# A change to a kernel

A Trainium2 kernel in raw Bass. Each change is traced through the code before it is run; then its result is given, and at the end why.

## The inputs

From the reference program:

~~~python
D_MODEL = 2048
BATCH = 1
SEQ = 512
DEPTH = 1
A_HEADS = 8
A_HEAD_DIM = 64
A_V_DIM = 2 * A_HEAD_DIM
A_WIDTH = A_HEADS * A_V_DIM
B_HEADS = 8
B_Q_LORA = 512
B_KV_LORA = 512
B_NOPE = 128
B_ROPE = 64
B_V_DIM = 128
B_WIDTH = B_HEADS * B_V_DIM
N_BRANCH = 2
ROPE_THETA = 10000.0
NORM_EPS = 1e-6
SUBLN_EPS = 1e-5
Q_BLOCK = 128
A_Q_COLS = A_HEADS * 2 * A_HEAD_DIM
A_K_COLS = A_HEADS * 2 * A_HEAD_DIM
A_V_COLS = A_WIDTH
A_G_COLS = A_WIDTH
B_CQ_COLS = B_Q_LORA
B_CKV_COLS = B_KV_LORA
B_KR_COLS = B_ROPE
B_G_COLS = B_WIDTH
MERGE_COLS = N_BRANCH * D_MODEL
_SIZES = [A_Q_COLS, A_K_COLS, A_V_COLS, A_G_COLS, B_CQ_COLS, B_CKV_COLS, B_KR_COLS, B_G_COLS, MERGE_COLS]
IN_COLS = sum(_SIZES)
SPLIT_POINTS = [int(v) for v in np.cumsum(_SIZES)[:-1]]
kernel_name = "hybrid_diffattn_mla_gated_encoder"
_drawn_inputs = setup_inputs
def setup_inputs(seed: int = 0) -> dict:
    key = jax.random.key(seed)
    ks = jax.random.split(key, 20)
    f32 = jnp.float32
    nrm = lambda k, shape, fan_in: jax.random.normal(k, shape, f32) * (fan_in ** -0.5)
    gain = lambda k, shape: 1.0 + 0.02 * jax.random.normal(k, shape, f32)
    x = jax.random.normal(ks[0], (BATCH, SEQ, D_MODEL), f32)
    offsets = jax.random.randint(ks[1], (BATCH, 1), 0, 1024, dtype=jnp.int32)
    positions = (jnp.arange(SEQ, dtype=jnp.int32)[None, :] + offsets).astype(jnp.int32)
    return {
        "x": x,
        "positions": positions,
        "norm_g": gain(ks[2], (DEPTH, D_MODEL)),
        "w_in": nrm(ks[3], (DEPTH, D_MODEL, IN_COLS), D_MODEL),
        "lam_q1": 0.1 * jax.random.normal(ks[4], (DEPTH, A_HEAD_DIM), f32),
        "lam_k1": 0.1 * jax.random.normal(ks[5], (DEPTH, A_HEAD_DIM), f32),
        "lam_q2": 0.1 * jax.random.normal(ks[6], (DEPTH, A_HEAD_DIM), f32),
        "lam_k2": 0.1 * jax.random.normal(ks[7], (DEPTH, A_HEAD_DIM), f32),
        "a_subln_g": gain(ks[8], (DEPTH, A_V_DIM)),
        "w_oa": nrm(ks[9], (DEPTH, A_WIDTH, D_MODEL), A_WIDTH),
        "q_norm_g": gain(ks[10], (DEPTH, B_Q_LORA)),
        "w_uq": nrm(ks[11], (DEPTH, B_Q_LORA, B_HEADS * (B_NOPE + B_ROPE)), B_Q_LORA),
        "kv_norm_g": gain(ks[12], (DEPTH, B_KV_LORA)),
        "w_ukv": nrm(ks[13], (DEPTH, B_KV_LORA, B_HEADS * (B_NOPE + B_V_DIM)), B_KV_LORA),
        "w_ob": nrm(ks[14], (DEPTH, B_WIDTH, D_MODEL), B_WIDTH),
        "w_out": nrm(ks[15], (DEPTH, D_MODEL, D_MODEL), D_MODEL),
        "final_g": gain(ks[16], (D_MODEL,)),
    }
def setup_inputs(seed=0):
    import zlib
    import numpy as np
    out = dict(_drawn_inputs(seed))
    spreads = {}
    factors = {'norm_g': 5.261,
     'lam_k1': 6.959,
     'lam_q2': 7.335,
     'lam_k2': 2.81,
     'a_subln_g': 8.0,
     'q_norm_g': 8.0,
     'kv_norm_g': 8.0,
     'final_g': 2.904}
    for name, (base, spread) in spreads.items():
        noise = np.random.default_rng([zlib.crc32(name.encode()), seed]).standard_normal(out[name].shape)
        drawn = base * np.exp(spread * noise) if base else spread * noise
        out[name] = __import__('jax').numpy.asarray(drawn.astype(out[name].dtype))
    for name, factor in factors.items():
        out[name] = (out[name] * factor).astype(out[name].dtype)
    return out
~~~

## The kernel

This version passes the check below. Parts that the changes do not touch are left out, as marked.

~~~python
import math
from collections import namedtuple
from contextlib import ExitStack
import concourse.bass as bass
from concourse import mybir
F32 = mybir.dt.float32
F32R = mybir.dt.float32r
I32 = mybir.dt.int32
ALU = mybir.AluOpType
ACT = mybir.ActivationFunctionType
AX_X = mybir.AxisListType.X
P = 128
SEQ, D_MODEL = 512, 2048
TOK = SEQ // P
KT = D_MODEL // P
HEADS = 8
A_DIM, B_NOPE, B_ROPE = 64, 128, 64
# ... lines 18 to 22 left out
B_SCALE = (B_NOPE + B_ROPE) ** -0.5
LAM_INIT = 0.8 - 0.6 * math.exp(-0.3 * 0)
SLOPE0, SLOPE_RATIO = 2.0 ** (-8.0 / HEADS), 2.0 ** (-8.0 / HEADS)
NORM_EPS, SUBLN_EPS = 1e-6, 1e-5
SLOTS = 4
AHEAD = 2
A_STEPS, C_STEPS, B_STEPS = 6, 8, 4
A_READS = 3
A_READ0 = HEADS * A_READS
C0 = HEADS * A_STEPS
KR_STEP, VB_STEP = 2, 4
C_TURN_AT = (4, 4, 5, 5, 8, 9, 10, 11)
C_TURN_BANK = (2, 3, 4, 5, 2, 3, 2, 3)
VB_COPIES = 2 * 4
B_READS = 3
B_READ0 = A_READ0 + 1
B0 = C0 + C_STEPS
Y0 = B0 + B_STEPS * HEADS - 2
Y_UNITS = [(0, 0), (1, 0), (0, 1), (1, 1), (2, 0), (2, 1), (3, 0), (3, 1)]
U_STEPS = 4
Y_STEPS = U_STEPS * len(Y_UNITS)
Y_END = Y0 + Y_STEPS
TURN_AT = {13: (0, 1), 14: (2, 3), 17: (4, 5), 18: (6, 7), 25: (8, 9), 26: (10, 11)}
# ... lines 46 to 51 stand in the diff
OWN_RAW = 4
V_SPLIT = 4
PASSES = [("V0", 0, range(V_SPLIT)), ("V", 0, range(V_SPLIT, HALF_K)), ("V1", 0, range(V_SPLIT))]
PASSES += [(kind, g, range(HALF_K)) for g in range(M_GROUPS) for kind in ("X", "Y")]
L_STEPS = KT // 4
OUT_PASSES = [("C", OUT_G, range(L_STEPS)), ("X", OUT_G, range(HALF_K)), ("Y", OUT_G, range(HALF_K)),
              ("L", OUT_G, range(L_STEPS))]
MID = 512
class MergeStep:
    def __init__(self, n, kind, g, i, first, final, n_sums):
        self.n, self.kind, self.g, self.k = n, kind, g, i
        self.hi = n % M_HI
        self.first, self.final = first, final
        self.sums = n_sums
        self.parts = 3 if kind == "X" else 4
def merge_steps():
    steps, n_sums = [], 0
    for kind, g, ks in PASSES + OUT_PASSES:
        for i in ks:
            n_sums += kind in ("X", "Y")
            steps.append(MergeStep(len(steps), kind, g, i, i == ks[0], i == ks[-1], n_sums))
    n_merge = len(steps) - sum(len(ks) for _, _, ks in OUT_PASSES)
    turn = [0] * M_RAW
    free = [0] * OWN_RAW + [HALF_K + V_SPLIT] * (M_RAW - OWN_RAW)
    for st in steps:
        if st.n == n_merge:
            free = [0] * OWN_RAW + [n_merge + L_STEPS] * (M_RAW - OWN_RAW)
        shared = HALF_K + V_SPLIT <= st.n < n_merge - M_RAW or n_merge + L_STEPS <= st.n < len(steps) - L_STEPS
        slots = range(M_RAW if shared else OWN_RAW)
        if st.n == len(steps) - L_STEPS - 1:
            slots = range(OWN_RAW, M_RAW)
        st.raw = min(slots, key=lambda slot: free[slot])
        turn[st.raw] += 1
        st.landed, st.free_at = 32 * turn[st.raw], free[st.raw]
        free[st.raw] = st.n + 1
        if st.n >= n_merge:
            st.hi = (st.n - n_merge) % M_HI
    steps[-1].hi = M_HI
# ... lines 90 to 92 left out
MID_SPLIT, MID_END = OUT0 + L_STEPS + HALF_K, OUT0 + L_STEPS + 2 * HALF_K
V_STEPS = HALF_K + V_SPLIT
V_HALF = HALF_K - 1
def end_of(kind, g):
    return max(st.n for st in MERGE if st.kind == kind and st.g == g) + 1
FIRST_END = [end_of("X", g) for g in range(M_GROUPS + 1)]
SECOND_END = [end_of("Y", g) for g in range(M_GROUPS + 1)]
SHARED_END = max(st.n for st in MERGE[:N_MERGE] if st.raw >= OWN_RAW) + 1
# ... lines 101 to 103 left out
assert SHARED_END < LATE_AT[0]
# ... lines 105 to 116 left out
def his_by(n):
    return n + 1 + sum(s <= n for s in HALVED)
# ... lines 119 to 122 left out
FINAL_STORES = [(1, "last", slice(3 * SEQ, 4 * SEQ)), (2, "start", slice(0, MID))]
X_PARTS = [(0, slice(0, D_MODEL // 2)), (0, slice(D_MODEL // 2, D_MODEL)), (1, slice(0, D_MODEL // 2)),
           (1, slice(D_MODEL // 2, D_MODEL)), (2, slice(0, D_MODEL)), (3, slice(0, D_MODEL))]
X_SPLIT = 2
X_HOME = [2, 3, 0, 1]
HALF_PIECE = SEQ
class Piece:
    def __init__(self, first, loop=0, stride=0):
        self.first = first
        self.slot = first % SLOTS
        self.n = loop * stride + first
        self.turn = loop * (stride // SLOTS) + first // SLOTS
    def after(self, k):
        return self.n + (k + 1)
Place = namedtuple("Place", "hi lo a21 a22 s12_raw s12_lo s12_hi s34_raw s34_lo s34_hi duos turn")
class Head:
    def __init__(self, h, base, loop=0):
        self.h, self.base, self.loop = h, base, loop
        self.own = (base // A_STEPS) % 2
    def piece(self, s):
        return Piece(self.base + s, self.loop, 2 * A_STEPS)
def pair_of_heads(i):
    return Head(i * 2 + 2, 2 * A_STEPS, i), Head(i * 2 + 3, 3 * A_STEPS, i)
def hybrid_encoder(nc, x, positions, norm_g, w_in, lam_q1, lam_k1, lam_q2, lam_k2, a_subln_g, w_oa,
                   q_norm_g, w_uq, kv_norm_g, w_ukv, w_ob, w_out, final_g, consts, out):
# ... lines 148 to 156 stand in the diff
        h_lo = at("h_lo", 32, [P, KT, SEQ], F32R)
        h_raw = at("h_raw", 32, [P, KT, SEQ])
        spare = at("spare", 0, [P, KT, SEQ])
        h_raw1 = at("h_raw1", 144, [P, KT, HALF_T])
        m_raw = at("m_raw", 64, [P, OWN_RAW, 4 * SEQ])
        m_lo = at("m_lo", 64, [P, OWN_RAW, 4 * SEQ], F32R)
        square_junk = at("square_junk", 96, [P, D_MODEL])
        s12_raw = at("s12_raw", 96, [P, HALF_K, 2, HALF_T])
        s12_lo = at("s12_lo", 96, [P, HALF_K, 2, HALF_T], F32R)
        s12_hi = at("s12_hi", 112, [P, HALF_K, 2, HALF_T], F32R)
        x_tok_in = at("x_tok_in", 128, [P, TOK, D_MODEL])
        s34_hi = at("s34_hi", 128, [P, HALF_K, 2, HALF_T], F32R)
        post_p1 = at("post_p1", 144, [P, 2 * SEQ])
        post_u2 = at("post_u2", 148, [P, 2 * SEQ])
        post_w = at("post_w", 152, [P, 2 * SEQ])
        post_x = at("post_x", 156, [P, 2 * SEQ])
        m_hi = at("m_hi", 160, [P, M_HI, 4 * SEQ], F32R)
        s34_raw = at("s34_raw", 184, [P, HALF_K, 2, HALF_T])
        s34_lo = at("s34_lo", 184, [P, HALF_K, 2, HALF_T], F32R)
        post_z = at("post_z", 200, [P, 2 * SEQ])
        gated = at("gated", 64, [P, 2 * HEADS * SEQ])
        c_tok = at("c_tok", 80, [P, 2, TOK, SEQ])
        dist = at("dist", 88, [P, TOK, SEQ])
        w_raw = at("w_raw", 96, [P, SLOTS, 1024])
        w_lo = at("w_lo", 96, [P, SLOTS, 1024], F32R)
        w_hi = at("w_hi", 112, [P, SLOTS, 1024], F32R)
        c_hi = at("c_hi", 128, [P, 2 * LT, SEQ], F32R)
        rope_n = at("rope_n", 128, [P, SEQ])
        c_lo = at("c_lo", 144, [P, 2 * LT, SEQ], F32R)
# ... lines 186 to 203 stand in the diff
        o_s34_raw = at("o_s34_raw", 176, [P, HALF_K, 2, HALF_T])
        o_s34_lo = at("o_s34_lo", 176, [P, HALF_K, 2, HALF_T], F32R)
# ... lines 206 to 213 stand in the diff
        start = at("start", 96, [P, TOK, SEQ])
        start_y = at("start_y", 104, [P, TOK, SEQ])
        last_x = at("last_x", 32, [P, TOK, SEQ])
        fg = at("fg", 40, [P, D_MODEL])
        kr_sum = at("kr_sum", 160, [P, SEQ])
        q_hl = at("q_hl", 160, [P, 2, SEQ], F32R)
        k_hl = at("k_hl", 164, [P, 2, SEQ], F32R)
        qa = at("qa", 160, [P, 2, SEQ], F32R)
        ka = at("ka", 164, [P, 2, SEQ], F32R)
        ka_lo = at("ka_lo", 198, [P, 2, SEQ], F32R)
        vT = at("vT", 168, [P, SEQ])
        vT_lo = at("vT_lo", 168, [P, SEQ], F32R)
        vT_hi = at("vT_hi", 142, [P, SEQ], F32R)
        vb_raw = at("vb_raw", 168, [P, TOK, P])
        v_hl = at("v_hl", 170, [P, 2, TOK, P], F32R)
        e = at("e", 174, [P, 2, 2, SEQ])
        e_b = at("e_b", 174, [P, 2, SEQ])
        rope_in = at("rope_in", 178, [P, SEQ])
        rope_sw = at("rope_sw", 180, [P, SEQ])
        pt = at("pt", 182, [P, 2, TOK, 2 * P], F32R)
        vb_keep = at("vb_keep", 182, [P, TOK, SEQ])
        oT = at("oT", 190, [P, SEQ])
        eg = at("eg", 192, [P, SEQ])
        cos_t = at("cos_t", 194, [P, SEQ])
        sin_t = at("sin_t", 196, [P, SEQ])
        kr_hi = at("kr_hi", 198, [P, SEQ], F32R)
        kr_lo = at("kr_lo", 200, [P, SEQ], F32R)
        qr_hl = at("qr_hl", 202, [P, SEQ], F32R)
        v_raw = at("v_raw", 202, [P, TOK, P])
        ones_sq = at("ones_sq", 204, [P, P], F32R)
        cst = at("cst", 204.5, [P, P + 2])
        small = at("small", 205.03125, [P, 160])
# ... lines 246 to 252 stand in the diff
        g_q, g_kv = small[:, 16:20], small[:, 20:24]
        g_sub = small[:, 24:25]
        lam = small[:, 25:26]
        ones = small[:, 26:27]
        mhalf = small[:, 27:31]
        pos_q = small[:, 31:35]
        x_ss, x_var, x_rstd = small[:, 35:39], small[:, 39:43], small[:, 43:47]
        mx, nm = small[:, 47:55], small[:, 55:63]
        sums, rs = small[:, 63:71], small[:, 71:79]
        c_ss, c_var, c_rstd = small[:, 99:107], small[:, 107:115], small[:, 139:147]
        f_ss = small[:, 99:115]
        f_sum, f_var, f_rstd = small[:, 115:119], small[:, 119:123], small[:, 123:127]
        lam_s, lam_e = small[:, 127:129], small[:, 129:131]
        half_pi = small[:, 131:132]
        g_sub_raw = small[:, 132:133]
        rs_lam = small[:, 133:135]
        eps_t = small[:, 147:148]
        x_half_ss, x_half_var = small[:, 135:137], small[:, 137:139]
        pos_qi = at("pos_qi", 187.75, [P, TOK], I32)
        duo = [ctx.enter_context(nc.psum_tensor(f"duo{i}", [P, 2 * SEQ], F32)) for i in range(4)]
        bank = [duo[i // 2][:, (i % 2) * SEQ:(i % 2 + 1) * SEQ] for i in range(8)]
        h_place = Place(h_hi, h_lo, h_raw1[:, 0:HALF_K, :], h_raw1[:, HALF_K:KT, :], s12_raw, s12_lo, s12_hi,
                        s34_raw, s34_lo, s34_hi, duo, 0)
        mg_place = Place(mg_hi, mg_lo, o_a21, o_a22, o_s12_raw, o_s12_lo, o_s12_hi, o_s34_raw, o_s34_lo, o_s34_hi,
# ... lines 277 to 281 left out
        a21_d = nc.dram_tensor("h_part", (P, HALF_K * HALF_T), F32, kind="Internal").ap()
        start_d = nc.dram_tensor("start_columns", (SEQ, MID), F32, kind="Internal").ap()
        sig_d = nc.dram_tensor("gates", (SEQ, 2 * D_MODEL), F32, kind="Internal").ap()
        ACC = bank[0:2]
        SC = bank[2:6]
        TR = bank[6]
        OB = bank[7]
# ... lines 289 to 359 left out
        LOW, HIGH = slice(0, 64), slice(64, P)
# ... lines 361 to 366 left out
        def blocks(own, first_shared, second_shared, st, p0, p1):
            if st.raw >= OWN_RAW:
                return (first_shared, second_shared)[st.raw - OWN_RAW][:, 2 * p0:2 * p1, HALF_T:SEQ]
            return own[:, st.raw, p0 * SEQ:p1 * SEQ].rearrange("p (a b) -> p a b", b=HALF_T)
        def raw_of(st, p0, p1):
            if st.n >= OUT0:
                return blocks(o_raw, o_spare, o_spare2, st, p0, p1)
            return blocks(m_raw, spare, h_raw, st, p0, p1)
        def lo_of(st, p0, p1):
            if st.n >= OUT0:
                return blocks(o_lo, mg_hi, mg_lo, st, p0, p1)
            return blocks(m_lo, h_hi, h_lo, st, p0, p1)
        def hi_of(st, p0, p1):
            own = o_hi[st.hi] if st.n >= OUT0 else m_hi[:, st.hi, :]
            return own[:, p0 * SEQ:p1 * SEQ].rearrange("p (a b) -> p a b", b=HALF_T)
        L_BANK = [6, 7, 0, 1]
        def y_bank(u, t):
            return bank[t % 2] if u == 0 else bank[4 * (u % 2) + t]
        def turn_bank(kt):
            return bank[kt] if kt < 4 else bank[4 + kt % 4]
        def group_cols(g, half):
            return slice((g - 1) * GROUP + half * SEQ, (g - 1) * GROUP + (half + 1) * SEQ)
        block = ctx.enter_context(nc.Block())
        @block.sync
        def _(sp):
# ... lines 392 to 432 left out
            def value_piece(g, half):
                piece = Piece(C0 + VB_STEP + 2 * g + half)
                raw = w_raw[:, piece.slot, :].rearrange("p (k h c) -> p k h c", k=2, h=4)
                parts = []
                for k in range(2):
                    r = (2 * half + k) * P
# ... lines 439 to 450 left out
            def merge_piece(n):
# ... lines 452 to 454 left out
                if st.kind in ("C", "L"):
                    col = 0 if st.kind == "C" else 3 * SEQ
                    parts = [(o_raw[:, st.raw, 2 * j * SEQ:2 * (j + 1) * SEQ].rearrange("p (k c) -> p k c", k=2),
# ... lines 458 to 466 left out
                def block(r, c0, width):
                    return w[0, r * P:(r + 1) * P, col + c0:col + c0 + width].rearrange("p (a b) -> p a b", b=HALF_T)
                if st.kind == "X":
                    parts = [(raw_of(st, 0, 2), block(st.k, 0, GROUP)), (raw_of(st, 2, 3), block(st.k + HALF_K, SEQ, SEQ))]
                else:
                    rows2 = (st.k, st.k + HALF_K) if st.kind == "Y" else (2 * st.k, 2 * st.k + 1)
# ... lines 473 to 475 left out
            def y_piece(i):
                cb, branch = Y_UNITS[i // U_STEPS]
# ... lines 478 to 480 left out
                load(piece, [(raw[:, j:j + 1, :], rows(w, 2 * (i % U_STEPS) + j, 1, cb * SEQ, SEQ)) for j in range(2)])
            def gates_in(u):
                cb, branch = Y_UNITS[u]
                col = branch * D_MODEL + cb * SEQ
                if u >= 2:
                    sp.wait_ge(y_read, TOK * (u - 1))
                sp.dma_start(sig[:, u % 2, :, :], sig_d[:, col:col + SEQ].rearrange("(t p) c -> p t c", p=P)
# ... lines 488 to 490 left out
            def out_loads():
                for n in range(OUT0, N_ALL):
                    if MERGE[n].raw >= OWN_RAW and MERGE[n].free_at == OUT0 + L_STEPS:
# ... lines 494 to 496 left out
                sp.dma_start(o_spare2[:, 0:HALF_K, HALF_T:SEQ], a21_d.rearrange("p (k c) -> p k c", c=HALF_T)
                             ).then_inc(a21_moved, 16)
                residual(mid, slice(MID, 3 * SEQ), mid_in)
                for out_n in start_out:
                    sp.wait_ge(out_n, 32)
                residual(start, slice(0, MID), start_in)
# ... lines 503 to 505 left out
                residual(last_x, slice(3 * SEQ, D_MODEL), last_in)
            sp.dma_start(cst[:, :], consts[:, :]).then_inc(cst_in, 16)
            for i, (t, cols) in enumerate(X_PARTS):
# ... lines 509 to 515 left out
            merge_piece(OWN_RAW - 1)
# ... lines 517 to 519 left out
            for n in range(OWN_RAW, N_MERGE):
# ... lines 521 to 523 left out
            sp.dma_start(h_raw[:, 0:HALF_K, HALF_T:SEQ], a21_d.rearrange("p (k c) -> p k c", c=HALF_T)).then_inc(a21_moved, 16)
# ... lines 525 to 529 left out
            for i, src in enumerate((lam_q1, lam_k1, lam_q2, lam_k2)):
# ... lines 531 to 536 left out
            def compressed_in(j):
                cols = slice((1 - j) * LORA, (2 - j) * LORA)
# ... lines 539 to 549 left out
            for g in range(2):
                for half in range(2):
                    value_piece(g, half)
                    if g == 0 and half == 0:
# ... lines 554 to 589 left out
        def _(pool):
# ... lines 591 to 596 left out
            def rsqrt(dst, src, ready, n, done):
                pool.wait_ge(ready, n)
                pool.tensor_tensor(dst, src, mhalf[:, 0:src.shape[1]], ALU.pow).then_inc(done, 1)
# ... lines 600 to 623 left out
        def _(act):
            def split_hi(piece, cols=2 * HALF_PIECE):
                act.wait_ge(landed[piece.slot], (piece.turn + 1) * 32)
# ... lines 627 to 681 left out
            def c_hi_of(i):
                act.wait_ge(c_turned, i + 1)
                act.activation(c_hi[:, i, :], bank[C_TURN_BANK[i]][:, :], ACT.Copy,
# ... lines 685 to 701 left out
            def merge_hi(n):
# ... lines 703 to 717 left out
                act.activation(hi_of(st, 0, st.parts), raw_of(st, 0, st.parts), ACT.Copy).then_inc(m_hi_ready, 1)
            def half_hi(n, half):
# ... lines 720 to 723 left out
                act.activation(hi_of(st, 2 * half, 2 * half + 2), raw_of(st, 2 * half, 2 * half + 2), ACT.Copy
                               ).then_inc(m_hi_ready, 1)
            def unit_hi(i):
                act.wait_ge(x_turned, i + 1)
                half = slice(0, HALF_T) if i < 8 else slice(HALF_T, SEQ)
                for j in range(2):
                    k = 2 * UNIT_PAIR[i] + j
                    last = act.activation(h_hi[:, k, half], bank[UNIT_BANK[i]][:, j * HALF_T:(j + 1) * HALF_T], ACT.Copy,
                                          scale=g_in[:, k:k + 1])
                last.then_inc(h_hi_ready, 1)
            def late_hi(j, place=h_place):
                if place.turn:
# ... lines 736 to 740 left out
                whole = o_spare2 if place.turn else h_raw
                ks = slice(4 * j, 4 * j + 4)
                act.activation(place.hi[:, ks, HALF_T:SEQ], whole[:, ks, HALF_T:SEQ], ACT.Copy).then_inc(late_hi_ready, 1)
            def s12_hi_of(j, place=h_place):
                act.wait_ge(s2_ready, 2 * place.turn + j + 1)
                ks = slice(4 * j, 4 * j + 4)
                act.activation(place.s12_hi[:, ks, :, :], place.s12_raw[:, ks, :, :], ACT.Copy).then_inc(s12_hi_ready, 1)
            def s34_hi_of(j, place=h_place):
                act.wait_ge(s3_ready, 2 * place.turn + j + 1)
                act.wait_ge(s4_ready, 2 * place.turn + j + 1)
                if place.turn:
                    act.wait_ge(m_turned, KT)
                ks = slice(4 * j, 4 * j + 4)
                act.activation(place.s34_hi[:, ks, :, :], place.s34_raw[:, ks, :, :], ACT.Copy).then_inc(s34_hi_ready, 1)
            def store_a21(place=h_place):
                act.wait_ge(h_raw_ready, 4 * 2 * (place.turn + 1))
                if place.turn:
                    act.wait_ge(a21_moved, 32)
                act.dma_start(a21_d.rearrange("p (k c) -> p k c", c=HALF_T), place.a21[:, :, :]).then_inc(a21_moved, 16)
            c_rows = (post_p1, post_u2, post_w, post_x)
            def keep_c(half):
                if half == 0:
# ... lines 763 to 768 left out
                for t in (2 * half, 2 * half + 1):
# ... lines 770 to 800 left out
            def keep_start(t):
# ... lines 802 to 807 left out
                act.activation(o_keep[:, t % 2, :], bank[t][:, :], ACT.Copy).then_inc(v_kept, 1)
# ... lines 809 to 817 left out
            def block_out(buf, g, low, right, done):
                cols = group_cols(g, right) if g else slice(right * SEQ, (right + 1) * SEQ)
                act.dma_start((sig_d if g else v_d)[low * HALF_T:(low + 1) * HALF_T, cols].rearrange(
# ... lines 821 to 925 left out
            def a_step(s, head, cur, prev):
# ... lines 927 to 935 left out
                if s == 2 and cur:
# ... lines 937 to 939 left out
                    for m, rows64 in enumerate((LOW, HIGH)):
# ... lines 941 to 946 left out
                if s == 4 and cur:
# ... lines 948 to 950 left out
                    for m, rows64 in enumerate((LOW, HIGH)):
                        for half in (LOW, HIGH):
                            last = act.activation(ka[half, m, :], other[rows64, :], ACT.Copy)
# ... lines 954 to 1056 left out
            def b_head(h, pair, prev):
                for s in range(B_STEPS):
                    half = s + AHEAD == B_STEPS + 1 or s + AHEAD == B_STEPS and pair[1] == LOW
                    if s == 1 and not prev:
                        proj_split_hi(q_hl[:, 0, :], b_banks(pair)[0][:, :], B0 + 1, HEADS * TOK, scored)
                    if s or prev:
                        split_hi(Piece(B0 + s + AHEAD, h, B_STEPS), HALF_PIECE if half else 2 * HALF_PIECE)
                    b_step(s, h, pair, True, prev)
                    if not s and not prev:
                        split_hi(Piece(B0 + s + AHEAD, h, B_STEPS), HALF_PIECE if half else 2 * HALF_PIECE)
# ... lines 1067 to 1071 left out
            def quarter_hi(i):
# ... lines 1073 to 1075 left out
                heads, toks = slice(4 * (i % 2), 4 * (i % 2) + 4), slice((i // 2) * HALF_T, (i // 2 + 1) * HALF_T)
# ... lines 1077 to 1085 left out
            def merged_hi(kt):
                act.wait_ge(m_turned, kt + 1)
                act.activation(mg_hi[:, kt, :], turn_bank(kt)[:, :], ACT.Copy).then_inc(mg_hi_ready, 1)
# ... lines 1089 to 1112 left out
            def square(part_of, t, c):
                if t or c:
                    act.wait_ge(f_squared, c * TOK + t)
                act.activation(o_junk[:, 0:part_of.shape[2]], part_of[:, t, :], ACT.Square,
# ... lines 1117 to 1156 left out
        def _(dve):
# ... lines 1158 to 1170 left out
            def pt_lo(head, t, src):
                dve.wait_ge(pt_hi_ready, tile_no(head, t))
                c = slice((t % 2) * P, (t % 2 + 1) * P)
# ... lines 1174 to 1245 left out
            def norm_tile(t):
# ... lines 1247 to 1258 left out
                if t != 1:
                    norm_x(t, slice(0, D_MODEL))
                else:
                    norm_x(t, slice(0, D_MODEL // 2))
                    norm_x(t, slice(D_MODEL // 2, D_MODEL))
            def part_lo(st, p0, p1, done):
                dve.tensor_tensor(lo_of(st, p0, p1), raw_of(st, p0, p1), hi_of(st, p0, p1).bitcast(F32),
# ... lines 1266 to 1289 left out
            def unit_lo(i):
                dve.wait_ge(h_hi_ready, i + 1)
                half = slice(0, HALF_T) if i < 8 else slice(HALF_T, SEQ)
                for j in range(2):
                    k = 2 * UNIT_PAIR[i] + j
                    last = dve.scalar_tensor_tensor(h_lo[:, k, half], bank[UNIT_BANK[i]][:, j * HALF_T:(j + 1) * HALF_T],
                                                    g_in[:, k:k + 1], h_hi[:, k, half].bitcast(F32),
                                                    ALU.mult, ALU.subtract)
                last.then_inc(h_lo_ready, 1)
            def late_lo(j, place=h_place):
                whole = o_spare2 if place.turn else h_raw
                ks = slice(4 * j, 4 * j + 4)
                dve.wait_ge(late_hi_ready, 2 * place.turn + j + 1)
                dve.tensor_tensor(place.lo[:, ks, HALF_T:SEQ], whole[:, ks, HALF_T:SEQ],
                                  place.hi[:, ks, HALF_T:SEQ].bitcast(F32), ALU.subtract).then_inc(late_lo_ready, 1)
            def whole_of(j, place=h_place):
                if place.turn:
# ... lines 1307 to 1312 left out
                ks = slice(4 * j, 4 * j + 4)
                low = slice(HALF_K + 4 * j, HALF_K + 4 * j + 4)
                for dst, k, toks in ((place.a21[:, ks, :], ks, slice(HALF_T, SEQ)),
                                     (place.a22[:, ks, :], low, slice(HALF_T, SEQ)),
                                     (place.s34_raw[:, ks, 0, :], ks, slice(0, HALF_T)),
                                     (place.s34_raw[:, ks, 1, :], low, slice(0, HALF_T))):
                    dve.tensor_tensor(dst, place.hi[:, k, toks].bitcast(F32), place.lo[:, k, toks].bitcast(F32), ALU.add
                                      ).then_inc(h_raw_ready, 1)
            def sums_of(j, place=h_place):
                ks = slice(4 * j, 4 * j + 4)
                s1, s2 = place.s12_raw[:, ks, 0, :], place.s12_raw[:, ks, 1, :]
                a11, a12, a21, a22 = place.s34_raw[:, ks, 0, :], place.s34_raw[:, ks, 1, :], place.a21[:, ks, :], place.a22[:, ks, :]
                done = 2 * place.turn + j + 1
# ... lines 1326 to 1332 left out
            def s12_lo_of(j, place=h_place):
                dve.wait_ge(s12_hi_ready, 2 * place.turn + j + 1)
                dve.wait_ge(s4_ready, 2 * place.turn + j + 1)
                ks = slice(4 * j, 4 * j + 4)
                dve.tensor_tensor(place.s12_lo[:, ks, :, :], place.s12_raw[:, ks, :, :], place.s12_hi[:, ks, :, :].bitcast(F32),
                                  ALU.subtract).then_inc(s12_lo_ready, 1)
            def s34_lo_of(j, place=h_place):
                dve.wait_ge(s34_hi_ready, 2 * place.turn + j + 1)
                ks = slice(4 * j, 4 * j + 4)
# ... lines 1342 to 1384 left out
            def out_u2_w():
# ... lines 1386 to 1390 left out
                dve.tensor_tensor(o_w[:, :, :], oc, o_u2[:, :, :], ALU.add).then_inc(w_ready, 1)
            def out_u3_c22():
# ... lines 1393 to 1395 left out
                dve.tensor_tensor(o_x[:, :, :], ob, o_w[:, :, :], ALU.add).then_inc(c22_ready, 1)
            def out_c12():
                dve.wait_ge(c_full, OUT_G + 1)
                dve.wait_ge(c22_ready, OUT_G + 1)
                dve.tensor_tensor(o_w[:, :, :], oc, o_w[:, :, :], ALU.add).then_inc(c12_ready, 1)
# ... lines 1401 to 1500 left out
            def a_step(s, head, cur, prev, first=False):
# ... lines 1502 to 1515 left out
                if s == 2 and cur:
                    dve.wait_ge(proj_hi, h * 2 + 1)
                    for m, (rows64, rest) in enumerate(((LOW, HIGH), (HIGH, LOW))):
# ... lines 1519 to 1530 left out
                if s == 4 and cur:
                    dve.wait_ge(proj_hi, h * 2 + 2)
                    for m, rows64 in enumerate((LOW, HIGH)):
# ... lines 1534 to 1572 left out
            def c_lo_of(i):
# ... lines 1574 to 1577 left out
                dve.scalar_tensor_tensor(c_lo[:, i, :], bank[C_TURN_BANK[i]][:, :], (g_kv, g_q)[i // LT][:, i % LT:i % LT + 1],
# ... lines 1579 to 1660 left out
            def b_head(h, pair, prev):
                for s in range(B_STEPS):
                    half = s + AHEAD == B_STEPS + 1 or s + AHEAD == B_STEPS and pair[1] == LOW
                    if s == 1 and not prev:
                        proj_split_lo(q_hl, b_banks(pair)[0], BH * 2 + 1)
                    if s or prev:
                        split_lo(Piece(B0 + s + AHEAD, h, B_STEPS), HALF_PIECE if half else 2 * HALF_PIECE)
                    b_step(s, h, pair, True, prev)
                    if not s and not prev:
                        split_lo(Piece(B0 + s + AHEAD, h, B_STEPS), HALF_PIECE if half else 2 * HALF_PIECE)
# ... lines 1671 to 1675 left out
            def quarter_lo(i):
                dve.wait_ge(ga_hi_ready, i + 1)
                heads, toks = slice(4 * (i % 2), 4 * (i % 2) + 4), slice((i // 2) * HALF_T, (i // 2 + 1) * HALF_T)
# ... lines 1679 to 1687 left out
            def gate_y(u, t):
                cb, branch = Y_UNITS[u]
# ... lines 1690 to 1693 left out
                if t == 0:
                    dve.wait_ge(sig_in[u % 2], 16 * (u // 2 + 1))
                    if branch == 0 and cb >= 2:
                        dve.wait_ge(m_turned, 4 * (cb - 1))
                    if branch and cb:
                        dve.wait_ge(merged_ready, TOK * cb)
                dst = merged[:, cb % 2, t, :] if branch == 0 else part[:, t, :]
                dve.tensor_tensor(dst, y_bank(u, t)[:, :], sig[:, u % 2, t, :], ALU.mult).then_inc(y_read, 1)
            def add_y(u, t):
                cb, branch = Y_UNITS[u]
                dve.wait_ge(y_read, TOK * u + t + 1)
                dve.tensor_tensor(merged[:, cb % 2, t, :], merged[:, cb % 2, t, :], part[:, t, :], ALU.add
# ... lines 1706 to 1712 left out
            def merged_lo(kt):
                dve.wait_ge(mg_hi_ready, kt + 1)
                dve.tensor_tensor(mg_lo[:, kt, :], turn_bank(kt)[:, :], mg_hi[:, kt, :].bitcast(F32),
# ... lines 1716 to 1780 left out
            for ready, block_of_c, t, c in ((c11_ready, o_p1, 0, 0), (c12_ready, o_w, 0, 1), (c21_ready, o_u2, 2, 0),
                                            (c22_ready, o_x, 2, 1)):
# ... lines 1783 to 1796 left out
            def add_x(t):
                dve.wait_ge(chunk_done, (TOK - 1) + t + 1)
                dve.wait_ge(last_in, 16)
                dve.tensor_tensor(last_x[:, t, :], bank[L_BANK[t]][:, :], last_x[:, t, :], ALU.add).then_inc(x_added, 1)
# ... lines 1801 to 1815 left out
        def _(pe):
            def three(dst, lhs_hi, lhs_lo, rhs_hi, rhs_lo, start, stop):
                pe.matmul(dst, lhs_hi, rhs_hi, start=start, stop=False)
                pe.matmul(dst, lhs_hi, rhs_lo, start=False, stop=False)
                return pe.matmul(dst, lhs_lo, rhs_hi, start=False, stop=stop)
            def tile(piece, c0, width=P):
                return w_hi[:, piece.slot, c0:c0 + width], w_lo[:, piece.slot, c0:c0 + width]
            def project(piece, dst, half, halves, rhs_hi, rhs_lo, k0, midway=None):
                pe.wait_ge(lo_ready, piece.after(0))
                for k in range(8):
                    if k == 4 and midway:
                        midway()
                    hi, lo = tile(piece, k * P)
                    last = three(dst[:, :], hi, lo, rhs_hi[:, k0 + k, :], rhs_lo[:, k0 + k, :],
                                 half == 0 and k == 0, half == halves - 1 and k == 7)
                last.then_inc(used, 1)
            def scores_a(head, t, first):
# ... lines 1833 to 1837 left out
                q = slice(t * P, (t + 1) * P)
                for m, dst in enumerate((a, b)):
                    pe.matmul(dst[:, :], qa[:, m, q], ka[:, m, :], start=True, stop=False)
                for m, dst in enumerate((a, b)):
                    last = pe.matmul(dst[:, :], qa[:, m, q], ka_lo[:, m, :], start=False, stop=True)
                last.then_inc(scored, 1)
            def scores_b(h, t, prev):
# ... lines 1845 to 1852 left out
                q = slice(t * P, (t + 1) * P)
# ... lines 1854 to 1859 left out
            def turn(src, dst, done):
                for k in range(TOK):
                    last = pe.transpose(dst[:, k * P:(k + 1) * P], src[:, k * P:(k + 1) * P], ident)
                last.then_inc(done, 1)
            def turn_p_a(head, t):
# ... lines 1865 to 1869 left out
                turn(e[:, t % 2, 0, :], TR, p_turned)
            def turn_p_b(head, t):
                pe.wait_ge(p_ready, tile_no(head, t))
                turn(e_b[:, t % 2, :], SC[t], p_turned)
            def pv(head, pair, in_a=False):
# ... lines 1875 to 1878 left out
                for k in range(TOK):
                    last = three(OB[:, pair * 2 * P:(pair + 1) * 2 * P], v_hl[:, 0, k, :], v_hl[:, 1, k, :],
# ... lines 1881 to 1887 left out
            def turn_unit(i, t):
                for j in range(2):
                    k = 2 * UNIT_PAIR[i] + j
                    c = j * HALF_T + (t % 2) * P
                    last = pe.transpose(bank[UNIT_BANK[i]][:, c:c + P], x_tok_in[:, X_HOME[t], k * P:(k + 1) * P], ident)
                return last
            def turn_whole(i):
                pe.wait_ge(h_lo_ready, i - 3)
                if i == 8:
                    pe.wait_ge(x_normed, TOK + 1)
                half = 2 * (i >= 8)
                turn_unit(i, half)
                turn_unit(i, half + 1).then_inc(x_turned, 1)
            for _ in range(WARM_UP):
                pe.matmul(bank[0][:, 0:P], ident, ident, start=True, stop=True)
            pe.wait_ge(x_normed, 1)
            for i in range(EARLY_UNITS):
                turn_unit(i, 0)
            for _ in range(WARM_UP_TURN):
                pe.matmul(bank[0][:, 0:P], ident, ident, start=True, stop=True)
            for i in range(EARLY_UNITS):
                pe.wait_ge(x_normed, 2 if i < HALF_K // 2 else 3)
                turn_unit(i, 1).then_inc(x_turned, 1)
            def block_of(place, which, k, j):
                if which in ("S1", "S2", "S3", "S4"):
# ... lines 1913 to 1920 stand in the diff
                place = place_of(st.g)
                dst = place.duos["ABCD".index(duo_no)]
                w_high, w_low = hi_of(st, part_no, part_no + 1), lo_of(st, part_no, part_no + 1)
                for j in range(2):
# ... lines 1925 to 1930 stand in the diff
                else:
                    pe.wait_ge(mg_lo_ready, KT)
# ... lines 1933 to 1942 stand in the diff
                return last
            def values(st, half):
                i = st.k
                if half == 0:
                    pe.wait_ge(h_lo_ready, i + 1)
                    first_k, last_k = 0, KT - 1
                else:
                    if st.n == V_SPLIT:
                        pe.wait_ge(h_lo_ready, len(UNIT_PAIR))
                    first_k, last_k = 2 * V_SPLIT, 2 * V_SPLIT - 1
                for j in range(2):
                    k = 2 * i + j
                    if st.n == 3 and j == 0:
                        pe.wait_ge(m_lo_first, 3)
                    if st.n in HALVED and j:
                        pe.wait_ge(m_lo_ready, st.n + 1)
                    for t in (2 * half, 2 * half + 1):
                        if st.n == 0 and j == 0 and t == 1:
                            pe.wait_ge(h_lo_ready, 2)
                        q = slice(t * P, (t + 1) * P)
                        for c in range(2):
                            if st.n == 0 and j == 0 and t == 0:
                                pe.wait_ge(m_lo_first, c + 1)
                            w_high, w_low = hi_of(st, 2 * j + c, 2 * j + c + 1), lo_of(st, 2 * j + c, 2 * j + c + 1)
                            last = three(bank[2 * t + c][:, :], h_hi[:, k, q], h_lo[:, k, q], w_high, w_low,
                                         k == first_k, k == last_k)
                return last
            def merge_product(n):
# ... lines 1971 to 1986 left out
                if st.kind == "X":
                    if (g == 0 or middle) and k % 4 == 0:
                        pe.wait_ge(s12_lo_ready, 2 * place_of(g).turn + k // 4 + 1)
# ... lines 1990 to 2025 left out
                else:
                    if (g == 0 or middle) and k % 4 == 0:
                        pe.wait_ge(s34_lo_ready, 2 * place_of(g).turn + k // 4 + 1)
# ... lines 2029 to 2118 left out
            def turn_c(i):
# ... lines 2120 to 2125 left out
                for t in range(TOK):
                    last = pe.transpose(bank[C_TURN_BANK[i]][:, t * P:(t + 1) * P], c_tok[:, j, t, k * P:(k + 1) * P], ident)
                last.then_inc(c_turned, 1)
            def rotary_keys(s):
                piece = Piece(C0 + s)
                pe.wait_ge(lo_ready, piece.after(0))
                for k in range(8):
# ... lines 2133 to 2136 left out
                    high = w_hi[:, piece.slot, k * P:k * P + B_ROPE]
                    if kt == 0:
                        pe.matmul(ACC[1][:, :], both, h_hi[:, kt, :], start=True, stop=False)
                    last = pe.matmul(ACC[1][LOW, :], high, h_lo[:, kt, :], start=False, stop=False)
# ... lines 2141 to 2149 left out
            def token_values(g):
                pieces = [Piece(C0 + VB_STEP + 2 * g + half) for half in range(2)]
                for t in range(TOK):
# ... lines 2153 to 2158 left out
                    q = slice(t * P, (t + 1) * P)
                    for kt in range(LT):
                        if t == 0 and kt % 2 == 0:
                            pe.wait_ge(lo_ready, pieces[kt // 2].after(0))
                        hi, lo = tile(pieces[kt // 2], kt % 2 * SEQ, SEQ)
                        last = three(SC[2 + j % 2][:, :], c_hi[:, kt, q], c_lo[:, kt, q], hi, lo, kt == 0, kt == LT - 1)
# ... lines 2165 to 2181 left out
            def up(piece, c0, dst, which, stride=2 * P):
                for k in range(LT):
                    hi, lo = tile(piece, k * stride + c0)
                    last = three(dst[:, :], hi, lo, c_hi[:, which * LT + k, :], c_lo[:, which * LT + k, :],
# ... lines 2186 to 2228 left out
                    b_extras(2 + s, h, pair, True, prev)
            b_up(0, (0, LOW), False)
            b_gate(0, (0, LOW), False)
            with pe.Fori(0, HEADS // 2 - 1) as i:
                b_up(i * 2 + 1, (i, HIGH), True)
                b_gate(i * 2 + 1, (i, HIGH), True)
                b_up(i * 2 + 2, (i + 1, LOW), True)
                b_gate(i * 2 + 2, (i + 1, LOW), True)
            last_h = HEADS - 1
            b_up(last_h, LAST_PAIR, True)
            def y_block(u, i, t, halves):
                branch = Y_UNITS[u][1]
                g_hi, g_lo = (ga_hi, ga_lo) if branch == 0 else (gb_hl[:, :, 0, :], gb_hl[:, :, 1, :])
                q = slice(t * P, (t + 1) * P)
                for k in range(2):
                    hi, lo = tile(Piece(Y0 + U_STEPS * u + i), k * SEQ, SEQ)
                    kt = 2 * i + k
                    last = three(y_bank(u, t)[:, :], g_hi[:, kt, q], g_lo[:, kt, q], hi, lo, kt == 0, kt == HEADS - 1)
                if i == U_STEPS - 1 and t < TOK - 1:
                    last.then_inc(y_done, 1)
                return last
            def turn_merged(kt):
# ... lines 2251 to 2257 stand in the diff
                pe.wait_ge(ga_lo_ready, s + 1)
                for i in (2 * (s % 2), 2 * (s % 2) + 1):
                    pe.wait_ge(lo_ready, Piece(Y0 + i).after(0))
                    for t in (2 * (s // 2), 2 * (s // 2) + 1):
                        if s == 0 and t == 1 and i == 0:
                            pe.wait_ge(acc_read, last_h * B_READS + B_READ0 + 3)
                        if s == 2 and i == 0:
                            pe.wait_ge(y_read, t - 1)
                        last = y_block(0, i, t, 2)
                        if t == TOK - 1:
                            last.then_inc(used, 1)
                if s < 2:
                    b_extras(s + 2, last_h, LAST_PAIR, True, True)
                else:
                    b_extras(s - 2, HEADS, None, False, True)
            for s in range(U_STEPS, Y_STEPS):
                u, i = s // U_STEPS, s % U_STEPS
                pe.wait_ge(lo_ready, Piece(Y0 + s).after(0))
                if u == 2 and i == 0:
                    pe.wait_ge(g_lo_ready, HEADS)
                for t in range(TOK):
                    if i == 0:
                        if u == 1 and t == TOK - 1:
                            pe.wait_ge(head_gated, 2 * HEADS)
                        if u == 2:
                            pe.wait_ge(y_read, TOK)
                        if u in (3, 6):
                            pe.wait_ge(y_read, TOK * (u - 2) + t + 1)
                        if u in (4, 5, 7):
                            pe.wait_ge(mg_lo_ready, {4: 0, 5: 4, 7: 8}[u] + t + 1)
                    last = y_block(u, i, t, 4)
                last.then_inc(used, 1)
                for kt in TURN_AT.get(s, ()):
                    turn_merged(kt)
            for n in range(OUT0, MID_END):
                merge_product(n).then_inc(m_used, 1)
                if n == OUT0:
# ... lines 2295 to 2301 stand in the diff
                    pe.wait_ge(c12_ready, OUT_G + 1)
                    pe.wait_ge(late_lo_ready, 4)
                for n in range(MID_END, N_ALL):
                    st = MERGE[n]
                    if t == 0:
# ... lines 2307 to 2313 stand in the diff
        'q_norm_g', 'w_uq', 'kv_norm_g', 'w_ukv', 'w_ob', 'w_out', 'final_g']
def kernel(**inputs):
    import numpy as _np
    import concourse.bacc as _bacc
    from concourse import mybir as _mybir
    from concourse.bass_utils import run_bass_kernel_spmd as _run
    consts = _np.zeros((P, P + 2), _np.float32)
    consts[:, 0:P] = _np.eye(P)
    half = B_ROPE // 2
    for m in range(P):
        consts[m, P] = 10000.0 ** (-(m % half) / half)
        consts[m, P + 1] = -1.0 if m % B_ROPE < half else 1.0
    nc = _bacc.Bacc("TRN2", target_bir_lowering=False, num_devices=1)
    arrays, args = {}, []
    for name, a in [(n, inputs[n]) for n in _INS] + [("consts", consts)]:
        a = _np.ascontiguousarray(a)
        arrays[f"in_{name}_dram"] = a
        args.append(nc.dram_tensor(f"in_{name}_dram", a.shape, _mybir.dt.from_np(a.dtype), kind="ExternalInput").ap())
    args.append(nc.dram_tensor("out_0_dram", (1, SEQ, D_MODEL), _mybir.dt.float32, kind="ExternalOutput").ap())
    hybrid_encoder(nc, *args)
    r = _run(nc, [arrays], core_ids=[0])
    return r.results[0]["out_0_dram"]
~~~

## The check

Each version is built for the chip and then run in the instruction-level simulator with its race detector on. The run must end, and the outputs must be finite and agree with the reference within bounds. A version can fail by a data race, a semaphore race, a deadlock, NaN or inf, wrong values, a read of memory that it has not written, or a refusal by the build. The simulator fills memory that was never written with NaN and refuses most reads of bytes that still belong to an earlier tile.

## Change 1, to the kernel above

~~~diff
--- before.py
+++ after.py
@@ -46,6 +46,9 @@
 TURN_OUT = (12, 13, 14, 15)
 GATED_AT = {2: (8, 9), 3: (12,), 4: (10, 11, 13), 5: (14, 15)}
 HALF_T, HALF_K = SEQ // 2, KT // 2
+BANKS, ROOM_AT, MOVED_BY = 512, (32, 64, 128), 64
+def of_pair(columns, j):
+    return columns.rearrange("p (c j) -> p j c", j=2)[:, j]
 M_GROUPS, GROUP = 5, 1024
 OUT_G = M_GROUPS
 M_RAW, M_HI = 6, 3
@@ -148,9 +151,10 @@
     ctx = ExitStack()
     with ctx:
         KB = 1024
-        base = (nc.sbuf_base + 2 * KB - 1) // (2 * KB) * (2 * KB)
-        def at(name, kb, shape, dt=F32):
-            return nc.alloc_sbuf_tensor_at(name, shape, dt, offset=base + int(kb * KB))
+        base = (nc.sbuf_base + BANKS - 1) // BANKS * BANKS
+        def at(name, kb, shape, dt=F32, off=0):
+            room = BANKS * sum(kb >= edge for edge in ROOM_AT)
+            return nc.alloc_sbuf_tensor_at(name, shape, dt, offset=base + int(kb * KB) + room + off)
         def sem(name):
             return ctx.enter_context(nc.semaphore(name))
         h_hi = at("h_hi", 0, [P, KT, SEQ], F32R)
@@ -186,18 +190,19 @@
         ga_hi = at("ga_hi", 0, [P, HEADS, SEQ], F32R)
         ga_lo = at("ga_lo", 16, [P, HEADS, SEQ], F32R)
         merged = at("merged", 32, [P, 2, TOK, SEQ])
-        sig = at("sig", 48, [P, 2, TOK, SEQ])
+        sig = at("sig", 48, [P, 2, TOK, SEQ], off=2 * MOVED_BY)
         mg_lo = at("mg_lo", 64, [P, KT, SEQ], F32R)
         mg_hi = at("mg_hi", 128, [P, KT, SEQ], F32R)
         gb_hl = at("gb_hl", 160, [P, HEADS, 2, SEQ], F32R)
         part = at("part", 192, [P, TOK, SEQ])
-        o_raw = at("o_raw", 0, [P, OWN_RAW, 4 * SEQ])
-        o_lo = at("o_lo", 0, [P, OWN_RAW, 4 * SEQ], F32R)
+        o_raw = at("o_raw", 0, [P, OWN_RAW, 4 * SEQ], off=MOVED_BY)
+        o_lo = at("o_lo", 0, [P, OWN_RAW, 4 * SEQ], F32R, MOVED_BY)
         o_spare = at("o_spare", 128, [P, KT, SEQ])
         o_spare2 = at("o_spare2", 64, [P, KT, SEQ])
-        o_hi = [at(f"o_hi{i}", kb, [P, 4 * SEQ], F32R) for i, kb in enumerate((48, 120, 112, 176))]
+        o_hi = [at(f"o_hi{i}", kb, [P, 4 * SEQ], F32R, off)
+                for i, (kb, off) in enumerate(((48, MOVED_BY), (120, MOVED_BY + 32), (112, MOVED_BY + 16), (176, MOVED_BY - 32)))]
         o_a21 = at("o_a21", 192, [P, HALF_K, HALF_T])
-        o_a22 = at("o_a22", 56, [P, HALF_K, HALF_T])
+        o_a22 = at("o_a22", 56, [P, HALF_K, HALF_T], off=MOVED_BY)
         o_s12_raw = at("o_s12_raw", 96, [P, HALF_K, 2, HALF_T])
         o_s12_lo = at("o_s12_lo", 96, [P, HALF_K, 2, HALF_T], F32R)
         o_s12_hi = at("o_s12_hi", 160, [P, HALF_K, 2, HALF_T], F32R)
@@ -206,8 +211,8 @@
         o_s34_hi = at("o_s34_hi", 32, [P, HALF_K, 2, HALF_T], F32R)
         o_p1 = at("o_p1", 192, [P, 2, SEQ])
         o_u2 = at("o_u2", 196, [P, 2, SEQ])
-        o_w = at("o_w", 56, [P, 2, SEQ])
-        o_x = at("o_x", 60, [P, 2, SEQ])
+        o_w = at("o_w", 56, [P, 2, SEQ], off=MOVED_BY)
+        o_x = at("o_x", 60, [P, 2, SEQ], off=MOVED_BY)
         o_keep = at("o_keep", 200, [P, 2, SEQ])
         o_junk = at("o_junk", 200, [P, 2 * SEQ])
         mid = at("mid", 160, [P, TOK, 2 * SEQ])
@@ -246,7 +251,7 @@
         pos_i = at("pos_i", 182, [P, SEQ], I32)
         pos_f = at("pos_f", 184, [P, SEQ])
         lam_in = at("lam_in", 186, [P, 6, A_DIM])
-        assert base + 206 * KB - 336 <= nc.sbuf_usable_end
+        assert base + 206 * KB + len(ROOM_AT) * BANKS - 336 <= nc.sbuf_usable_end
         ident = cst[:, 0:P]
         inv_freq, rope_sign = cst[:, P:P + 1], cst[:, P + 1:P + 2]
         g_in = small[:, 0:KT]
@@ -1913,8 +1918,13 @@
                     i = int(which[1]) - 1
                     c = slice(j * P, (j + 1) * P)
                     high, low = ((place.s12_hi, place.s12_lo), (place.s34_hi, place.s34_lo))[i // 2]
+                    if place.turn:
+                        return of_pair(high[:, k, i % 2, :], j), of_pair(low[:, k, i % 2, :], j)
                     return high[:, k, i % 2, c], low[:, k, i % 2, c]
                 k0, t0 = {"A11": (0, 0), "A12": (HALF_K, 0), "A22": (HALF_K, HALF_T)}[which]
+                if place.turn:
+                    half = slice(t0, t0 + HALF_T)
+                    return of_pair(place.hi[:, k0 + k, half], j), of_pair(place.lo[:, k0 + k, half], j)
                 c = slice(t0 + j * P, t0 + (j + 1) * P)
                 return place.hi[:, k0 + k, c], place.lo[:, k0 + k, c]
             def product(st, duo_no, which, part_no):
@@ -1925,6 +1935,9 @@
                     hi, lo = block_of(place, which, st.k, j)
                     last = three(dst[:, j * SEQ:(j + 1) * SEQ], hi, lo, w_high, w_low, st.first, st.final)
                 return last
+            def merged_tile(kt, t):
+                half = slice(t // 2 * HALF_T, (t // 2 + 1) * HALF_T)
+                return of_pair(mg_hi[:, kt, half], t % 2), of_pair(mg_lo[:, kt, half], t % 2)
             def start_columns(st):
                 if st.k < KT // 4 - 1:
                     pe.wait_ge(mg_lo_ready, 4 * st.k + 4)
@@ -1933,10 +1946,9 @@
                 for t in range(TOK):
                     if st.first:
                         pe.wait_ge(y_read, TOK * 6 + t + 1)
-                    q = slice(t * P, (t + 1) * P)
                     for j in range(4):
                         kt = 4 * st.k + j
-                        last = three(bank[t][:, :], mg_hi[:, kt, q], mg_lo[:, kt, q], hi_of(st, j, j + 1),
+                        last = three(bank[t][:, :], *merged_tile(kt, t), hi_of(st, j, j + 1),
                                      lo_of(st, j, j + 1), kt == 0, kt == KT - 1)
                     if st.final and t < TOK - 1:
                         last.then_inc(chunk_done, 1)
@@ -2251,7 +2263,8 @@
                 cb, c = kt // 4, kt % 4
                 pe.wait_ge(merged_ready, TOK * (cb + 1))
                 for t in range(TOK):
-                    last = pe.transpose(turn_bank(kt)[:, t * P:(t + 1) * P], merged[:, cb % 2, t, c * P:(c + 1) * P], ident)
+                    half = slice(t // 2 * HALF_T, (t // 2 + 1) * HALF_T)
+                    last = pe.transpose(of_pair(turn_bank(kt)[:, half], t % 2), merged[:, cb % 2, t, c * P:(c + 1) * P], ident)
                 last.then_inc(m_turned, 1)
             pe.wait_ge(acc_read, last_h * B_READS + B_READ0 + 2)
             for s in range(U_STEPS):
@@ -2295,7 +2308,6 @@
                     for kt in TURN_OUT:
                         turn_merged(kt)
             for t in range(TOK):
-                q = slice(t * P, (t + 1) * P)
                 if t == 0:
                     pe.wait_ge(c22_ready, OUT_G + 1)
                 if t == 2:
@@ -2307,7 +2319,7 @@
                         pe.wait_ge(m_lo_ready, n + 1)
                     for j in range(4):
                         kt = 4 * st.k + j
-                        last = three(bank[L_BANK[t]][:, :], mg_hi[:, kt, q], mg_lo[:, kt, q], hi_of(st, j, j + 1),
+                        last = three(bank[L_BANK[t]][:, :], *merged_tile(kt, t), hi_of(st, j, j + 1),
                                      lo_of(st, j, j + 1), kt == 0, kt == KT - 1)
                 last.then_inc(chunk_done, 1)
 _INS = ['x', 'positions', 'norm_g', 'w_in', 'lam_q1', 'lam_k1', 'lam_q2', 'lam_k2', 'a_subln_g', 'w_oa',
~~~

### Trace

**Step 1, the hunks in order.**
- New `BANKS = 512`, `ROOM_AT`, `MOVED_BY = 64` and `of_pair`, a stride-2 view of a column range.
- `at` aligns the base to 512 instead of 2048, adds 512 bytes of room per edge (32, 64, 128 KB) at or below `kb`, and takes `off`.
- `sig` gets +128; `o_raw`, `o_lo`, `o_a22`, `o_w`, `o_x` get +64; `o_hi` gets +64, +96, +80, +32.
- The space assertion grows by 1536.
- `block_of` reads stride-2 columns when `place.turn` is set.
- `merged_tile` replaces `q` slices in `start_columns` and in the last loop, where `q` is dropped.
- `turn_merged` transposes into stride-2 PSUM columns. No semaphore line changes.

**Step 2, space.** The old top is 206·1024 − 336 = 210608 bytes past the base; the new top is 212144. The margin is about 700 bytes, and rounding to 512 costs at most 511. The exact `nc.sbuf_base` is not printed, but on that figure the assertion holds. `small` ends at 205.03125 KB + 640 = 210592, plus 1536 = 212128, inside the asserted top.

**Step 3, does any buffer straddle an edge?** A buffer that starts below an edge and runs past it would change its overlap with a buffer starting at the edge. `h_hi` and `spare` run 0–32; `ga_lo` 16–32; `h_lo`, `h_raw` 32–64; `merged` 32–48 and `sig` 48–64; `mg_lo`, `o_spare2` 64–96; `gated` 64–96; `c_tok` 80–96; `w_hi` and `s12_hi` 112–128; `x_tok_in`, `mg_hi` and `o_spare` 128–160. All end on an edge at most, so the unshifted buffers keep their relations and each edge gains a 512-byte gap. The raw/lo aliases (`o_raw`/`o_lo`) move by the same 64.

**Step 4, ends of the shifted buffers.**
- `o_raw` ends at 32 KB + 64; `merged` and `o_s34_hi` begin at 32 KB + 512. Clear.
- `sig` ends at 64 KB + 512 + 128 = 64 KB + 640; `mg_lo` begins at 64 KB + 1024. Clear.
- `o_a22` ends at 64 KB + 576, as does `o_x`. Clear.
- `o_hi[0]` covers 48 KB + 576 to 56 KB + 576, exactly where `o_a22` and `o_w` begin. No overlap.
- `o_hi[2]` ends at 120 KB + 1104; `o_hi[1]` begins at 120 KB + 1120 and ends at 128 KB + 1120, below `mg_hi` at 128 KB + 1536.
- `o_hi[2]` starts 80 bytes above the end of `start_y` and `o_s12_raw`. Clear.

**Step 5, which new bytes are shared with older tenants?** Is a weight slot overwritten before its last use? `w_hi` slots are 4 KB from 112. `Y0 = 56 + 32 - 2 = 86`, so the last unit uses pieces 114, 115, 116, 117, in slots 2, 3, 0, 1. `o_hi[2]` was slots 0 and 1 and now also takes 80 bytes of slot 2. Slot 2's last piece is 114, used before 116 and 117, and matmuls complete in program order, so any wait good for slots 0 and 1 covers it. `o_hi[1]` loses part of slot 2 and gains only gap bytes.

`o_hi[0]` lies over `sig[0]`, whose range starts 64 bytes later; its first 64 bytes are now an unused gap after `merged`. `o_a22` and `o_w` gain the last 64 bytes of `sig[0]` (unit 6) besides `sig[1]` (unit 7). Their writers and `gate_y` are all on the Vector engine, and unit 6 is gated before unit 7, so a wait on `y_read` that covers unit 7 covers unit 6 too.

**Step 6, `o_hi[3]`.** It now spans 176 KB + 32 to 184 KB + 32 (room aside), so it takes 32 bytes of `o_s34_lo[:, 4]`, as each k is 2 KB. Can those bytes still be wanted? It serves only the last step, relative number 23. Steps 12–19 are the Y pass, and k = 4 is step 16. Step 22 has hi slot 22 % 3 = 1, the slot of step 19. If the Activation queue splits 22 before 23 and waits for its slot, step 19 is already done, hence step 16. The body of `merge_hi` is left out, so this order is inferred from the slot reuse.

**Step 7, `o_raw` over `ga_hi`/`ga_lo`.** Slot 0 was `ga_hi` kt 0–3 and now adds 64 bytes of kt 4; slots 1 and 2 similarly take the next neighbour, and slot 3 spills into the gap. A load released partway through unit 6 would then hit operands still in use. The waits that hold these loads are in left-out lines. Every `y_block` of unit 6 reads hi and lo, and unit 7 reads only `gb_hl`, so a wait on unit 6's end covers all of it. This stays the least settled place, with no printed line showing a fault.

**Step 8, the interleave.** For t = 0, `half` is 0:256 and j = 0: columns 0, 2, …, 254. For t = 1: 1, 3, …, 255. For t = 2: 256, 258, …; t = 3: 257, …, 511. All 512 columns are written, once each. Data are fp32; the PSUM page's pairwise-write warning concerns 1- and 2-byte transposes, so a step of 8 bytes lands where addressed. Each transpose may clear the bank's bits, but data stay, and nothing accumulates.

**Step 9, do all readers follow the new order?** `merged_hi` and `merged_lo` copy whole banks position for position. `whole_of`, `sums_of`, `s12_lo_of`, `late_hi`, `late_lo` and the `a21_d` round trip are elementwise on 256-column halves. The sums pair position p of the first half with p of the second, and both halves use the same permutation. Matmul readers: `start_columns` and the last loop go through `merged_tile(kt, t)`, giving `of_pair(..., t % 2)`, the columns written for t. `block_of` under `place.turn` handles S1–S4 and A11, A12, A22, with `t0` selecting the half; j = 0 and 1 return tokens j·128 onward, the same output rows as before. `values` and `rotary_keys` read `h_hi`, not interleaved; `h_place` has turn 0 and keeps contiguous slices. `mg_place`'s turn is in a left-out line, but `late_hi` picks `o_spare2` by it, so it is nonzero.

**Step 10, operand legality.** `of_pair` yields [128, 128] with element step 2, partition from dim 0. The TensorE page's column step range for Fast Weight Load is −1023 to 1024, so step 2 is within it. All shifts are multiples of 4. The dropped `q` has no remaining printed use in either loop. `merged_tile` is defined before its callers run, and `at` receives `off` positionally fifth in `o_lo` and `o_hi`.

**Step 11, weighing.** No printed line yields a wrong value, an unwritten byte or a new unordered access. The riskiest new access is the 64-byte spill of the `o_raw` loads into the next `ga` tile, with the unseen waits; next is the 32-byte spill of `o_hi[3]`, closed if step 22 waits for slot 1. The interleaved reads close with `merged_tile` and the `place.turn` branches. The forecast is a pass, with a race over the spilled bytes as the chief alternative.

Verdict before the run: it passes the check (chance of passing: 82 in 100).

### Result

The version was refused by the build.

~~~text
AssertionError: SBUF tensor o_hi2_93 offset=132688 not aligned to 32
  line 2345, in kernel: hybrid_encoder(nc, *args)
  line 202, in hybrid_encoder: o_hi = [at(f"o_hi{i}", kb, [P, 4 * SEQ], F32R, off)
  line 157, in at: return nc.alloc_sbuf_tensor_at(name, shape, dt, offset=base + int(kb * KB) + room + off)
~~~

## Trying a fix

The build refuses `o_hi2_93` because its offset, 132688, is not a multiple of 32. In `at`, 112·1024 = 114688, `room` adds 2·512 = 1024, and the change's `MOVED_BY + 16` adds 80. The remainder is a base of 16896, which is 33·512. Base, kilobytes and room are all multiples of 32, while 80 leaves 16, so the `+ 16` set the fault off. Trace step 10 asked only for multiples of 4. The repair needs a shift that is a multiple of 32 and keeps `o_hi[2]` from overlapping `o_hi[1]`. `MOVED_BY + 32` gives 96: the buffer ends at 120 KB + 1120, exactly where `o_hi[1]` begins. It also stays off the 64-byte shift of `o_lo`, as 80 did. Every other printed shift (32, 64, 96, 128) and every fractional `kb` is already a multiple of 32 bytes.

~~~diff
--- before.py
+++ after.py
@@ -201,5 +201,5 @@
         o_spare2 = at("o_spare2", 64, [P, KT, SEQ])
         o_hi = [at(f"o_hi{i}", kb, [P, 4 * SEQ], F32R, off)
-                for i, (kb, off) in enumerate(((48, MOVED_BY), (120, MOVED_BY + 32), (112, MOVED_BY + 16), (176, MOVED_BY - 32)))]
+                for i, (kb, off) in enumerate(((48, MOVED_BY), (120, MOVED_BY + 32), (112, MOVED_BY + 32), (176, MOVED_BY - 32)))]
         o_a21 = at("o_a21", 192, [P, HALF_K, HALF_T])
         o_a22 = at("o_a22", 56, [P, HALF_K, HALF_T], off=MOVED_BY)
~~~

The offset becomes 132704, or 4147·32, so this refusal goes. `o_hi[2]` only abuts `o_hi[1]`; its spill into weight slot 2 grows from 80 to 96 bytes, whose last piece, 114, is used before 116 and 117. With base 16896 the asserted top is 229040, under 224 KiB. What the refusal may still hide is a race over the `o_raw` or `o_hi[3]` spills, whose waits are left out. A pass remains likely. Chance of passing: 82 in 100.

The patched version passed the check.

The build now accepts all the offsets and the whole check passes, so the patch cures the fault for the check; the patched version was not run on a chip. It gives up only the separate shift of `o_hi[2]`, which is now 96 like that of `o_hi[1]`. The spills named in the forecast, those of `o_raw` and `o_hi[3]`, stay in and raised no race. No other printed offset needs mending.

## Why change 1 failed

The rule that `alloc_sbuf_tensor_at`, as `at` calls it in this kernel, takes only offsets that are multiples of 32 comes from the build's message. The Trainium skill's SBUF page gives the element alignment of an operand, 4 bytes here, which the refused offset meets; the allocator's rule is stricter, and the two do not conflict. Before the change, `at` had no `off`: a base rounded to 2 KB plus the printed `kb` values always gave such a multiple.

On a chip. The build refuses this version, so no program exists and nothing reaches a chip.

The trace in hindsight. Step 10 fell short. Its sentence "All shifts are multiples of 4" is true, but the step took the operand rule as the only alignment rule and never asked what the allocator demands. Step 4 had even formed the end 1104 for `o_hi[2]`, which is not a multiple of 32; 1120, for `o_hi[1]`, is 35·32. The printed code hinted at the grain: `cst` at 204.5 KB holds 520 bytes, yet `small` starts at 205.03125 KB, the next multiple of 32 after its end.

Step 2's conclusion on space holds, as the patched version keeps the assertion and passes.

Step 11's forecast of a pass was wrong: it weighed a race as the chief alternative and never a refusal by the build.

To carry over. When a change adds byte offsets to hand-placed `alloc_sbuf_tensor_at` buffers, reduce each final offset modulo 32, the allocator's grain in this message; being a multiple of the element size is not enough.
